# A change to a kernel

A Trainium2 kernel in raw Bass. Each change is traced through the code before it is run; then its result is given, and at the end why.

## The inputs

From the reference program:

~~~python
D_MODEL = 1024
BATCH = 1
SEQ = 256
DEPTH = 2
MEM_LEN = 256
MLA_HEADS = 8
MLA_NOPE = 64
MLA_ROPE = 32
MLA_V = 64
Q_LORA = 384
KV_LORA = 256
ROPE_THETA = 10000.0
Q_BLOCK = 128
HG_HEADS = 4
HG_KDIM = 128
HG_VDIM = 128
HG_CHUNK = 64
MEM_HEADS = 4
MEM_HDIM = 128
D_FF = 2816
N_BRANCH = 3
NORM_EPS = 1e-6
MLA_QK = MLA_NOPE + MLA_ROPE
HG_K = HG_HEADS * HG_KDIM
HG_V = HG_HEADS * HG_VDIM
MEM_W = MEM_HEADS * MEM_HDIM
IN_SPLITS = (Q_LORA, KV_LORA, MLA_ROPE, HG_K, HG_K, HG_V, HG_V, MEM_W, N_BRANCH * D_MODEL)
D_IN = sum(IN_SPLITS)
CHUNK = 64
MIX_WIDTH = D_MODEL
RWKV_HEADS = 8
RWKV_HEAD_DIM = 64
RWKV_WIDTH = RWKV_HEADS * RWKV_HEAD_DIM
DECAY_LORA = 64
ICL_LORA = 64
GATE_LORA = 128
RWKV_IN = 3 * RWKV_WIDTH + DECAY_LORA + ICL_LORA + GATE_LORA
RET_HEADS = 4
RET_QK_DIM = 64
RET_V_DIM = 128
RET_QK_WIDTH = RET_HEADS * RET_QK_DIM
RET_V_WIDTH = RET_HEADS * RET_V_DIM
RET_IN = 2 * RET_QK_WIDTH + 2 * RET_V_WIDTH
PROJ_WIDTH = RWKV_IN + RET_IN
LN_X_EPS = 64e-5
def setup_inputs(seed=0):
    out = dict(first_inputs(seed))
    for name, value in second_inputs(seed + 1).items():
        if name != "x":
            out[name + "_2"] = value
    return out
def setup_inputs(seed=0):
    import zlib
    import numpy as np
    out = dict(_drawn_inputs(seed))
    spreads = {}
    factors = {'q_lat_norm': 8.0,
     'kv_lat_norm': 6.675,
     'hg_out_norm': 3.937,
     'mem_norm': 8.0,
     'ffn2_norm': 2.922,
     'k_k_2': 3.215,
     'ln_x_b_2': 8.0}
    for name, (base, spread) in spreads.items():
        noise = np.random.default_rng([zlib.crc32(name.encode()), seed]).standard_normal(out[name].shape)
        drawn = base * np.exp(spread * noise) if base else spread * noise
        out[name] = __import__('jax').numpy.asarray(drawn.astype(out[name].dtype))
    for name, factor in factors.items():
        out[name] = (out[name] * factor).astype(out[name].dtype)
    return out
~~~

## The kernel

This version passes the check below. Parts that the changes do not touch are left out, as marked.

~~~python
from contextlib import ExitStack
import concourse.bass as bass
import numpy as np
from concourse import mybir
F32 = mybir.dt.float32
F32R = mybir.dt.float32r
BF16 = mybir.dt.bfloat16
I32 = mybir.dt.int32
U8 = mybir.dt.uint8
ALU = mybir.AluOpType
ACT = mybir.ActivationFunctionType
AX = mybir.AxisListType.X
P = 128
T = 256
TT = T // P
D = 1024
DC = D // P
DEPTH = 2
FF = 2816
FP = FF // T
EPS = 1e-6
SLOTS = 3
UNIT = 2048
MLA_H, NOPE, ROPE, MLA_V = 8, 64, 32, 64
QK = NOPE + ROPE
# ... lines 26 to 34 left out
STAGES = 3
# ... lines 36 to 40 left out
    def sem(self, name):
        if name not in self.sems:
            self.sems[name] = self.ctx.enter_context(self.nc.semaphore(name))
        return self.sems[name]
# ... lines 45 to 48 left out
    def after(self, eng, name, key=0):
# ... lines 50 to 58 left out
    parts, at, n = [], {}, 0
# ... lines 60 to 63 left out
        at[name] = (n, a.shape[1])
# ... lines 65 to 119 left out
VEC2 = [("ffn1_norm_2", 8), ("mix_norm_2", 8), ("ffn2_norm_2", 8), ("shift_mu_2", 14), ("w0_2", 4), ("a0_2", 4),
        ("k_k_2", 4), ("k_a_2", 4), ("r_k_2", 4), ("ln_x_w_2", 4), ("ln_x_b_2", 4),
        ("block_norm", 8)]
N1 = sum(n for _, n in VEC1)
N2 = sum(n for _, n in VEC2)
def columns(vec):
    at, n = {}, 0
    for name, rows in vec:
# ... lines 128 to 131 left out
def program(nc, ins, out, plan, counted, const_at):
    layer1_units = 2 * FFN_UNITS + MIX1_UNITS
    layer2_units = 2 * FFN_UNITS + MIX2_UNITS
    block2_unit = DEPTH * layer1_units
    all_units = block2_unit + DEPTH * layer2_units
    with ExitStack() as ctx:
        def sb(name, shape, dt=F32):
            return ctx.enter_context(nc.sbuf_tensor(name, shape, dt))
        sig = Signals(nc, ctx, plan, counted)
        sem, done, after = sig.sem, sig.done, sig.after
        raw = sb("raw", [P, SLOTS, UNIT])
        w_hi = sb("w_hi", [P, SLOTS, UNIT], F32R)
        w_lo = sb("w_lo", [P, SLOTS, UNIT], F32R)
        x = sb("x", [P, DC, T])
        xg_at = nc.sbuf_base
        x_hi = sb("x_hi", [P, DC, T], F32R)
        x_lo = sb("x_lo", [P, DC, T], F32R)
# ... lines 149 to 158 stand in the diff
        rope_sin = sb("rope_sin", [P, T])
# ... lines 160 to 166 stand in the diff
        def at(name, slot, shape, dt=F32):
            return nc.alloc_sbuf_tensor_at(name, [shape[0], *shape[1:]], dt, offset=base + int(slot * 4096))
        def over_x(name, slot, shape, dt=F32):
            return nc.alloc_sbuf_tensor_at(name, [shape[0], *shape[1:]], dt, offset=xg_at + int(slot * 4096))
        ps = ctx.enter_context(nc.psum_tensor("ps", [P, 8, 512], F32))
        def C(name):
            o, n = const_at[name]
            return cst[:, o:o + n]
        ident = C("ident")
        raw_full = [sem(f"raw_full{s}") for s in range(SLOTS)]
        hi_ready = sem("hi_ready")
        lo_ready = sem("lo_ready")
        unit_used = sem("unit_used")
# ... lines 180 to 185 stand in the diff
        sqrt_ready = sem("sqrt_ready")
        rms_ready = sem("rms_ready")
# ... lines 188 to 194 left out
        cur_ready = sem("cur_ready")
# ... lines 196 to 198 left out
        def split_hi(act, q, slot):
            act.wait_ge(raw_full[slot], q * 16 + 16)
            act.wait_ge(unit_used, q * 3 + slot + 1)
            nc.scalar.copy(w_hi[:, slot, :], raw[:, slot, :]).then_inc(hi_ready, 1)
        def split_lo(dve, q, slot):
            dve.wait_ge(hi_ready, q * 3 + slot + 1)
            nc.vector.tensor_tensor(w_lo[:, slot, :], raw[:, slot, :], w_hi[:, slot, :].bitcast(F32),
                                    ALU.subtract).then_inc(lo_ready, 1)
# ... lines 207 to 210 left out
        def mm3(out_ap, wh, wl, ah, al, first, last, moving_w=False):
            for n, (w, a) in enumerate(((wh, ah), (wh, al), (wl, ah))):
                l, r = (a, w) if moving_w else (w, a)
                mm = nc.tensor.matmul(out_ap, l, r, start=first and n == 0, stop=last and n == 2,
                                      skip_group_check=True)
# ... lines 216 to 269 stand in the diff
        tb = at("tb", 3, [P, 2, T])
        hid = at("hid", 3.5, [P, 2, T])
        h_hi = at("h_hi", 4, [P, 2, T], F32R)
        h_lo = at("h_lo", 4.5, [P, 2, T], F32R)
        rms2 = rms[:, :].unsqueeze(1).broadcast_to([P, 2, T])
        def pair(bank):
            return ps[:, bank, :].rearrange("p (a t) -> p a t", a=2)
        def ffn_sp(sp, q, w_in_a, w_in_b, w_out):
# ... lines 278 to 283 left out
            with sp.Fori(1, FP) as i:
                cols(q + i - 1, 2, w_in_a(i))
# ... lines 286 to 292 stand in the diff
            def high(i):
                act.wait_ge(h_done, f * FP + i + 1)
                nc.scalar.copy(h_hi[:, :, :], hid[:, :, :]).then_inc(hh_done, 1)
            nc.scalar.preload_act_table_set("silu_and_others")
            split_hi(act, q + 1, 0)
            silu(0)
            split_hi(act, q + 1, 1)
            high(0)
            with act.Fori(1, FP) as i:
                split_hi(act, q + i, 2)
                silu(i)
                split_hi(act, q + i + 1, 0)
# ... lines 305 to 311 stand in the diff
            def take_b(i, q_, slot):
                unit_done(dve, q_, slot)
                nc.vector.tensor_tensor(tb[:, :, :], pair(5), rms2, ALU.mult).then_inc(tb_done, 1)
                dve.wait_ge(tb_done, f * FP + i + 1)
                dve.wait_ge(silu_done, f * FP + i + 1)
                nc.vector.tensor_tensor(hid[:, :, :], silu_a[:, :, :], tb[:, :, :], ALU.mult).then_inc(h_done, 1)
            def low(i):
                dve.wait_ge(hh_done, f * FP + i + 1)
                nc.vector.tensor_tensor(h_lo[:, :, :], hid[:, :, :], h_hi[:, :, :].bitcast(F32),
                                        ALU.subtract).then_inc(hl_done, 1)
            dve.wait_ge(rms_ready, n + 1)
            split_lo(dve, q + 1, 0)
            take_a(0, q, 0)
            take_b(0, q, 1)
            split_lo(dve, q + 1, 1)
            low(0)
            with dve.Fori(1, FP) as i:
                take_a(i, q + i - 1, 2)
                split_lo(dve, q + i, 2)
                take_b(i, q + i, 0)
# ... lines 332 to 337 stand in the diff
                else:
                    unit_done(dve, q + FP - 1, 2)
# ... lines 340 to 345 stand in the diff
                for k in range(DC):
                    if first:
                        pe.wait_ge(xg_ready, n * 8 + k + 1)
                    for m in range(2):
                        o = k * T + m * P
                        last = mm3(ps[:, bank, m * T:(m + 1) * T], *tile3(slot, o, P), x_hi[:, k, :], x_lo[:, k, :],
                                   k == 0 and m == 0, k == DC - 1 and m == 1)
                last.then_inc(unit_used, 1)
            def output(q_, slot, i, final=False):
                unit_split(pe, q_, slot)
                pe.wait_ge(hl_done, f * FP + i + 1)
                for d in range(DC):
                    for k in range(2):
                        last = mm3(ps[:, d // 2, (d % 2) * T:(d % 2 + 1) * T], *tile3(slot, k * D + d * P, P),
# ... lines 360 to 365 left out
            for b in range(4):
                mm(ps[:, b, :], zero_w[:, :], zeros, True, False)
# ... lines 368 to 389 left out
        def prologue_pe(pe):
# ... lines 391 to 403 left out
            for p in range(DC // 2):
                pe.wait_ge(x_new, p + 1)
                for c in (2 * p, 2 * p + 1):
                    for tt in range(TT):
                        o = (c % 2) * T + tt * P
                        last = nc.tensor.transpose(ps[:, p, o:o + P], mem_rows[:, tt, c * P:(c + 1) * P], ident)
                last.then_inc(turned_mem, 1)
            for c in range(DC):
                pe.wait_ge(memsq_ready, c // 2 + 1)
                last = mm(ps[:, 5, 0:T], C("ones"), mem_sq[:, c, :], c == 0, c == DC - 1)
            last.then_inc(mem_sum, 1)
            pe.wait_ge(sem("zeroed"), 1)
        def prologue_act(act):
# ... lines 417 to 421 left out
            nc.scalar.activation(var[:, :], var[:, :], ACT.Sqrt).then_inc(mem_sqrt, 1)
# ... lines 423 to 429 left out
        def prologue_dve(dve):
            count = [0]
            def step(ins_):
                ins_.then_inc(pro, 1)
                count[0] += 1
# ... lines 435 to 440 stand in the diff
                nc.vector.tensor_copy(x[:, 2 * p:2 * p + 2, :], pair(p)).then_inc(x_new, 1)
            dve.wait_ge(turned_vec, 1)
            for n in range(3):
                step(nc.vector.tensor_copy(vec[:, VEC_AT[n]:VEC_AT[n] + ROWS[n]], ps[:, 4, n * P:n * P + ROWS[n]]))
# ... lines 445 to 448 left out
            nc.vector.tensor_scalar(var[:, :], ps[:, 5, 0:T], 1.0 / D, EPS, ALU.mult, ALU.add).then_inc(mem_var, 1)
            TS, TTo = nc.vector.tensor_scalar, nc.vector.tensor_tensor
            h0, h1 = (vec[:, l * N1 + COL1["hg_lower_bounds"]:][:, 0:HG_H] for l in range(DEPTH))
            p0, p1 = lb_tmp[:, 0, :], lb_tmp[:, 1, :]
            t2 = lb_tmp[:, 2, :]
            step(TTo(t2, h0, h1, ALU.max))
            step(TTo(p0, h0, t2, ALU.subtract))
            step(TTo(p1, h1, t2, ALU.subtract))
            dve.sem_inc(lb_ready, 1)
            dve.wait_ge(lb_ln, 1)
            step(TTo(t2, p0, p1, ALU.add))
            step(nc.vector.reciprocal(t2, t2))
            step(TTo(p0, p0, t2, ALU.mult))
            step(TTo(p1, p1, t2, ALU.mult))
            step(TTo(p1, p0, p1, ALU.add))
            for l, p in enumerate((p0, p1)):
                step(TTo(lb_small[:, l, :], p, p0, ALU.subtract))
            step(TS(lb_small[:, 6:8, :], lb_small[:, 0:2, :], -1.0, 1.0, ALU.mult, ALU.add))
            step(TS(lb_tmp[:, 0:2, :], lb_small[:, 0:2, :], 1e-19, None, ALU.max))
            step(TS(lb_tmp[:, 2:4, :], lb_small[:, 6:8, :], 1e-19, None, ALU.max))
            step(TS(lb_small[:, 2:4, :], lb_small[:, 0:2, :], 1e-19, -1e30, ALU.is_lt, ALU.mult))
            dve.sem_inc(lb_ready, 1)
            dve.wait_ge(lb_ln, 2)
            step(TTo(lb_small[:, 2:4, :], lb_small[:, 2:4, :], lb_tmp[:, 0:2, :], ALU.add))
# ... lines 473 to 492 left out
            dve.sem_inc(ang_ready, 1)
# ... lines 494 to 509 left out
        def V(ins_, key=None, then=False):
            own = vector_sig(ins_, key)
            if key is None or then:
                after(nc.vector, "vector_done", own)
# ... lines 514 to 521 left out
        def need(eng, **keys):
            for name, key in keys.items():
                for k in (key if isinstance(key, list) else [key]):
                    after(eng, name + "_done", k)
# ... lines 526 to 588 left out
        def mix1_sp(sp, l, n, q):
# ... lines 590 to 612 left out
            for b, name in enumerate(("w_o_mla", "w_o_hg", "w_o_mem")):
                for h in range(4):
                    unit(U_GATE[b] + h, from_w("w_in", D, O_GATE + b * D + h * 256, 256), DC, 256)
                for h in range(2):
                    unit(U_O[b] + h, from_w(name, 512, h * 512, 512), 4, 512)
            for h in range(4):
                unit(U_OUT + h, from_w("w_out", D, h * 256, 256), DC, 256)
        LEVELS = (1, 2, 4, 8, 16, 32, 64)
        def halves(t, h):
            v = t[:, :, :].rearrange("p a (b two h) -> p (a b) two h", two=2, h=h)
            nb = 4 * T // (2 * h)
            return v[:, :, 0, :], v[:, :, 1, :], v[:, :, 0, h - 1:h].broadcast_to([P, nb, h])
        def mix1_pool(pool, l, n, q):
            norm_pool(pool, n)
            need(pool, vector="g_cum")
            for lev, h in enumerate(LEVELS + (128,)):
# ... lines 629 to 635 left out
                if h == P:
                    G(nc.gpsimd.tensor_tensor(du, up_, C("ones").unsqueeze(1).broadcast_to([P, HG_H, P]), ALU.mult),
# ... lines 638 to 644 left out
                _, qu, _ = halves(hg_q, h)
                ol, ou, _ = halves(hg_kq, h)
# ... lines 647 to 653 stand in the diff
            split(4)
            nc.scalar.preload_act_table_set("silu_and_others")
# ... lines 656 to 664 left out
            A(nc.scalar.activation(c_all_r[:, :, :], c_all_r[:, :, :], ACT.Sqrt), "c_sqrt")
            nc.scalar.preload_act_table_set("natural_log_exp_and_others")
            for c in range(5):
                need(act, vector=("c_norm", c))
                o = (COL1["q_lat_norm"] + c) if c < 3 else (COL1["kv_lat_norm"] + c - 3)
                A(nc.scalar.activation(c_hi[:, c, :], c_all[:, c, :], ACT.Copy, scale=cur[:, o:o + 1]), ("c_hi", c))
            split(9)
            split(10)
            def values(h):
                unit_done(act, *uq_(q, U_HI + h))
                for tt in range(TT):
                    A(nc.scalar.activation(hg_v[:, tt, h * 256:(h + 1) * 256], ps[:, h, tt * T:(tt + 1) * T],
                                           ACT.Copy, scale=rms_col[:, tt:tt + 1]), ("hg_v", h, tt))
                split(11 + h)
            need(act, vector="z")
# ... lines 680 to 686 stand in the diff
            need(act, vector="ab_diff")
            A(nc.scalar.activation(hg_d[:, :, :], hg_d[:, :, :], ACT.Abs))
            A(nc.scalar.activation(hg_d[:, :, :], hg_d[:, :, :], ACT.Exp, scale=-1.0))
# ... lines 690 to 761 left out
            for b in range(3):
                for h in range(4):
# ... lines 764 to 768 left out
                    if b == 0 and h == 1:
                        need(act, vector="o_hg_var")
                        A(nc.scalar.activation(o_hg_r[:, :, :], o_hg_r[:, :, :], ACT.Sqrt), "o_hg_sqrt")
# ... lines 772 to 775 left out
                        high(range(4))
                if b == 0:
# ... lines 778 to 790 stand in the diff
                unit_done(dve, *uq_(q, j))
            TTo, TS, STT = nc.vector.tensor_tensor, nc.vector.tensor_scalar, nc.vector.scalar_tensor_tensor
            lbs = lb_small[:, :, :].rearrange("p (k l) h -> p k l h", l=DEPTH)
            V(nc.vector.tensor_copy(lb_cur[:, :, :].unsqueeze(2), lbs[:, 1:4, bass.ds(l, 1), :]), "lb_cur")
# ... lines 795 to 798 left out
            V(TTo(c_all[:, 4, :], ps[:, 2, 0:T], rms[:, :], ALU.mult))
            V(TTo(kr[0:QK, :], ps[0:QK, 2, T:2 * T], rms[0:QK, :], ALU.mult), "c_all")
# ... lines 801 to 810 left out
            V(TS(c_all_r[:, 0, :], ps[:, 6, 0:T], 1.0 / Q_LORA, EPS, ALU.mult, ALU.add))
            V(TS(c_all_r[:, 1, :], ps[:, 6, T:2 * T], 1.0 / KV_LORA, EPS, ALU.mult, ALU.add), "c_var")
            need(dve, scalar="c_sqrt")
            V(nc.vector.reciprocal(c_all_r[:, :, :], c_all_r[:, :, :]))
            for c in range(5):
                V(TTo(c_all[:, c, :], c_all[:, c, :], c_all_r[:, c // 3, :], ALU.mult), ("c_norm", c))
            for c in range(5):
                need(dve, scalar=("c_hi", c))
                o = (COL1["q_lat_norm"] + c) if c < 3 else (COL1["kv_lat_norm"] + c - 3)
                V(STT(out=c_lo[:, c, :], in0=c_all[:, c, :], scalar=cur[:, o:o + 1],
# ... lines 821 to 861 left out
            scale = QK ** -0.5
# ... lines 863 to 929 left out
            for b in range(3):
                for h in range(4):
# ... lines 932 to 938 left out
                    if b == 0 and h >= 2:
# ... lines 940 to 942 left out
                        V(nc.vector.reciprocal(half, half), ("o_hg_r", h), h == 3)
# ... lines 944 to 961 left out
                if b == 0:
# ... lines 963 to 965 left out
                    V(STT(out=o_hg[:, :, :], in0=o_hg[:, :, :], scalar=cur[:, o:o + 1], in1=hg_gate[:, :, :],
# ... lines 967 to 969 left out
            for h in range(4):
                if h:
                    split(40 + h)
# ... lines 973 to 978 stand in the diff
            started = set()
            for i in range(k):
                if first_wait:
                    first_wait(i)
                for off, o, bank in outs:
                    last = mm3(o, *tile3(s, i * width + off, P), rhs_hi[:, i, :], rhs_lo[:, i, :],
# ... lines 985 to 999 left out
        def keep_warm(k, bank):
            for _ in range(k):
                mm(ps[:, bank, :], zero_w[:, :], zeros)
        def cols2(bank):
            return [(0, ps[:, bank, 0:T], bank), (P, ps[:, bank, T:2 * T], bank)]
        def mix1_pe(pe, l, n, q):
            def w_in(j, bank):
                project(pe, q, j, 256, x_hi, x_lo, DC, 256, cols2(bank))
            project(pe, q, 0, 256, x_hi, x_lo, DC, 256, cols2(0),
                    first_wait=lambda i: pe.wait_ge(xg_ready, n * 8 + i + 1))
# ... lines 1010 to 1022 left out
            pe.wait_ge(var_ready, n + 1)
# ... lines 1024 to 1215 left out
        e_end = sb("e_end", [P, 4, NCH])
# ... lines 1217 to 1232 left out
        s_rk = [over_x("s_rk0", 0, [P, 8, P]), over_x("s_rk1", 1, [P, 8, P])]
        s_ak = [over_x("s_ak0", 2, [P, 8, P]), over_x("s_ak1", 3, [P, 8, P])]
# ... lines 1235 to 1240 left out
        state_new = at("state_new", 2.5, [P, 4, P])
        y_t = at("y_t", 5, [P, 4, T])
# ... lines 1243 to 1250 stand in the diff
            return cur[:, o:o + 1]
        def mix2_sp(sp, l, n, q):
            def w_in(j, c0):
                q_, s = uq_(q, j)
                ring_load(sp, q_, s, raw[:, s, :].rearrange("p (k n) -> p k n", k=DC),
                          ins["w_in_2"][bass.ds(l, 1), :, c0:c0 + 256].rearrange("o (k p) n -> p (o k) n", p=P))
# ... lines 1257 to 1262 left out
            sp.dma_start(raw[0:64, s, 0:512], ins["w_lora_up_2"][bass.ds(l, 1), :, :].rearrange(
                "o k n -> (o k) n")).then_inc(sem("ups_loaded"), 16)
            sp.dma_start(raw[64:P, s, 0:512], ins["a_lora_up_2"][bass.ds(l, 1), :, :].rearrange(
                "o k n -> (o k) n")).then_inc(sem("ups_loaded"), 16)
            ring_load(sp, q_, s, raw[:, s, 512:1024], ins["g_lora_up_2"][bass.ds(l, 1), :, :].rearrange(
# ... lines 1268 to 1270 left out
            for h in range(4):
                q_, s = uq_(q, U_OUT2 + h)
                ring_load(sp, q_, s, raw[:, s, :].rearrange("p (k n) -> p k n", k=DC),
                          ins["w_out_2"][bass.ds(l, 1), :, h * 256:h * 256 + 256].rearrange(
                              "o (k p) n -> p (o k) n", p=P))
        def mask8(name):
            return C(name).unsqueeze(1).broadcast_to([P, 8, P])
        def mix2_pool(pool, l, n, q):
            norm_pool(pool, n)
            def bcast(name):
                o = COL2[name]
                return cur[:, o:o + 4].unsqueeze(2).broadcast_to([P, 4, T])
# ... lines 1283 to 1293 left out
            for tt in range(TT):
                need(pool, vector=("n_low", tt))
                G(TT_(z_low[tt][:, :, :], n_low[tt][:, :, :], mask8("low1"), ALU.mult))
                G(TT_(z_low[tt][:, :, :], z_low[tt][:, :, :], mask8("ident"), ALU.add), ("z_low", tt))
            for i, h in enumerate(LEVELS2):
                for tt in range(TT):
                    need(pool, tensor=("w1", i - 1, tt) if i else ("rb", TT - 1), vector=("n_low", tt))
# ... lines 1301 to 1307 stand in the diff
                split(j)
# ... lines 1309 to 1313 left out
            A(nc.scalar.activation(la[:, 1, :], la[:, 1, :], ACT.Sigmoid))
            A(nc.scalar.copy(la_hi[:, :, :], la[:, :, :]), "la_hi")
# ... lines 1316 to 1322 stand in the diff
                    A(nc.scalar.activation(ret_v[:, tt, h * 256:(h + 1) * 256], ps[:, 2 + h, tt * T:(tt + 1) * T],
                                           ACT.Copy, scale=rms_col[:, tt:tt + 1]), ("ret_v", h, tt))
# ... lines 1325 to 1332 left out
            A(nc.scalar.activation(head_stat[0:8, :], head_stat[0:8, :], ACT.Sqrt), "kk_sqrt")
            need(act, vector="y")
            A(nc.scalar.activation(glog[:, :, :], decay[:, :, :], ACT.Abs))
            A(nc.scalar.activation(glog[:, :, :], glog[:, :, :], ACT.Exp, scale=-1.0))
# ... lines 1337 to 1341 left out
            A(nc.scalar.activation(e_ng[:, :, :], decay[:, :, :], ACT.Exp, scale=-1.0), "e_ng")
# ... lines 1343 to 1349 left out
            A(nc.scalar.activation(head_stat[0:8, :], head_stat[0:8, :], ACT.Sqrt), "o_ret_sqrt")
# ... lines 1351 to 1369 left out
            A(nc.scalar.copy(ret_hi[:, :, :], o_ret[:, :, :]), "ret_hi")
            need(act, vector="y_centred")
            A(nc.scalar.activation(y_sq[:, :, :], y_t[:, :, :], ACT.Square), "y_sq")
            need(act, vector="y_var")
            A(nc.scalar.activation(head_stat[0:8, :], head_stat[0:8, :], ACT.Sqrt), "y_sqrt")
# ... lines 1375 to 1387 stand in the diff
                unit_done(dve, *uq_(q, j))
# ... lines 1389 to 1508 left out
            for c in range(NCH):
# ... lines 1510 to 1512 left out
                if c < NCH - 1:
# ... lines 1514 to 1516 left out
                    V(TTo(state[:, :, :], state_new[:, :, :], e_end[:, :, c:c + 1].broadcast_to([P, 4, P]),
# ... lines 1518 to 1526 left out
            V(nc.vector.reciprocal(head_stat[0:8, :], head_stat[0:8, :]), "y_r")
# ... lines 1528 to 1537 left out
            for h in range(4):
                if h:
                    split(16 + h)
# ... lines 1541 to 1546 stand in the diff
            def naturals(src, bank, key):
                for tt in range(TT):
                    for f in range(4):
                        last = nc.tensor.transpose(ps[:, bank + tt, f * P:(f + 1) * P],
                                                   src[:, f, tt * P:(tt + 1) * P], ident)
                tensor_sig(last, key)
            def head_sums(kind, src, bank, key):
                for f in range(4):
                    last = mm(ps[0:8, bank, 0:T], C("sum_" + kind)[:, 8 * f:8 * f + 8], src[:, f, :], f == 0, f == 3)
                tensor_sig(last, key)
            def head_spread(bank, ready, key):
                need(pe, vector=ready)
                for f in range(4):
                    last = mm(ps[:, bank + f // 2, (f % 2) * T:(f % 2 + 1) * T],
                              C("spread")[0:8, f * P:(f + 1) * P], head_stat[0:8, :], f % 2 == 0, f % 2 == 1)
                tensor_sig(last, key)
            def output(h, chunks, wait=False):
                q_, s = uq_(q, U_OUT2 + h)
                unit_split(pe, q_, s)
                for c in chunks:
                    hi_, lo_ = (y_hi, y_lo) if c < 4 else (ret_hi, ret_lo)
                    if wait and c % 2 == 0:
                        need(pe, vector=("y_lo", c // 2))
                    for off, o, _ in cols2(h):
                        last = mm3(o, *tile3(s, c * 256 + off, P), hi_[:, c % 4, :], lo_[:, c % 4, :],
                                   c == 4 and off == 0, c == 3)
                if 3 in chunks:
                    last.then_inc(unit_used, 1)
            def w_in(j, bank):
                project(pe, q, j, 256, x_hi, x_lo, DC, 256, cols2(bank))
            project(pe, q, 0, 256, x_hi, x_lo, DC, 256, cols2(0),
                    first_wait=lambda i: pe.wait_ge(xg_ready, n * 8 + i + 1))
# ... lines 1579 to 1771 left out
        def vec_src(name, l, rows):
            a = ins[name]
            if l is None:
                return a.rearrange("(r p) -> r p", p=P)
            a = a[l]
            if len(a.shape) == 2:
# ... lines 1778 to 1780 left out
        ROWS = [DEPTH * N1, N2, N2]
        VEC_AT = [0, DEPTH * N1, DEPTH * N1 + N2]
        block_norm = [at_ + COL2["block_norm"] for at_ in VEC_AT[1:]]
        mid_stage = DEPTH * STAGES
        final_stage = mid_stage + 1 + DEPTH * STAGES
        block = ctx.enter_context(nc.Block())
        def layer_stage(blk, l, j):
            n = (mid_stage + 1 if blk else 0) + l * STAGES + j
            f = (blk * DEPTH + l) * 2 + (0 if j == 0 else 1)
            per = (layer2_units if blk else layer1_units) // 3
            mid = (MIX2_UNITS if blk else MIX1_UNITS) // 3
            q = l * per + (block2_unit // 3 if blk else 0) + (0, FFN_UNITS // 3, FFN_UNITS // 3 + mid)[j]
            return n, f, q
        def run(eng, ffn, mixer1, mixer2, between=None):
            for blk, mixer in ((0, mixer1), (1, mixer2)):
                if blk and between:
                    between()
                with eng.Fori(0, DEPTH) as l:
                    sig.block, sig.layer = blk, l
                    for j in range(STAGES):
                        n, f, q = layer_stage(blk, l, j)
                        if j == 1:
# ... lines 1803 to 1808 stand in the diff
        @block.sync
        def _(sp):
# ... lines 1811 to 1815 left out
            def ffn(sp, blk, l, j, n, f, q):
                if blk == 0:
                    w = ins[("w_ffn1_in", None, "w_ffn2_in")[j]]
                    wo = ins[("w_ffn1_out", None, "w_ffn2_out")[j]]
                    a = lambda i: w[bass.ds(l, 1), :, bass.ds(i * T, T)].rearrange("o (k p) n -> p (o k) n", p=P)
                    b = lambda i: w[bass.ds(l, 1), :, bass.ds(i * T + FF, T)].rearrange("o (k p) n -> p (o k) n", p=P)
                else:
                    pre = ("ffn1", None, "ffn2")[j]
                    wg, wu, wo = ins[f"{pre}_w_gate_2"], ins[f"{pre}_w_up_2"], ins[f"{pre}_w_down_2"]
                    a = lambda i: wg[bass.ds(l, 1), :, bass.ds(i * T, T)].rearrange("o (k p) n -> p (o k) n", p=P)
                    b = lambda i: wu[bass.ds(l, 1), :, bass.ds(i * T, T)].rearrange("o (k p) n -> p (o k) n", p=P)
                c = lambda i: wo[bass.ds(l, 1), bass.ds(i * T, T), :].rearrange("o (k p) n -> p (o k) n", p=P)
                ffn_sp(sp, q, a, b, c)
            run(sp, ffn, mix1_sp, mix2_sp)
            for s in range(SLOTS):
                ring_load(sp, all_units // 3, s, raw[:, s, :], ins["w_ffn1_out"][0, 0:256, :].rearrange(
# ... lines 1832 to 1835 left out
            sp.wait_ge(out_done, 16)
            for s in range(SLOTS):
# ... lines 1838 to 1845 stand in the diff
        @block.scalar
        def _(act):
            act.dma_start(cst[:, :], ins["constants"]).then_inc(ld, 16)
            act.dma_start(mask_rows[:, :], ins["hg_masks"]).then_inc(ld, 16)
            act.dma_start(pos_i[:, :], ins["positions"].broadcast_to([P, T])).then_inc(ld, 16)
            for tile, r, rows, name, l in vec_loads()[0::2]:
                act.dma_start(vecs[tile][r:r + rows, :], vec_src(name, l, rows)).then_inc(ld, 16)
            split_hi(act, 0, 0)
# ... lines 1854 to 1891 stand in the diff
            for c in range(DC):
                nc.vector.scalar_tensor_tensor(out=xn[:, c, :], in0=x[:, c, :], scalar=fg(c), in1=rms[:, :],
# ... lines 1894 to 1900 left out
        def _(pe):
            pe.sem_inc(unit_used, 3)
            prologue_pe(pe)
            def ffn(pe, blk, l, j, n, f, q):
                ffn_pe(pe, q, f, n)
            run(pe, ffn, mix1_pe, mix2_pe, lambda: norm_pe(pe, mid_stage))
            norm_pe(pe, final_stage)
            xn = at("xn_pe", 2, [P, DC, T])
            for tt in range(TT):
                for hf in range(2):
                    for c in range(4):
                        pe.wait_ge(sem("xn_ready"), hf * 4 + c + 1)
                        last = nc.tensor.transpose(ps[:, tt * 2 + hf, c * P:(c + 1) * P],
                                                   xn[:, hf * 4 + c, tt * P:(tt + 1) * P], ident)
# ... lines 1915 to 1936 left out
~~~

## The check

Each version is built for the chip and then run in the instruction-level simulator with its race detector on. The run must end, and the outputs must be finite and agree with the reference within bounds. A version can fail by a data race, a semaphore race, a deadlock, NaN or inf, wrong values, a read of memory that it has not written, or a refusal by the build. The simulator fills memory that was never written with NaN and refuses most reads of bytes that still belong to an earlier tile.

## Change 1, to the kernel above

~~~diff
--- before.py
+++ after.py
@@ -149,10 +149,9 @@
         rms = sb("rms", [P, T])
         rms_col = sb("rms_col", [P, TT])
         var = sb("var", [P, T])
-        var_col = sb("var_col", [P, TT])
         cst = sb("cst", [P, ins["constants"].shape[1]])
         hg_mask = sb("hg_mask", [P, 8, P], U8)
-        vec = sb("vec", [P, DEPTH * (N1 + N2)])
+        vec = sb("vec", [P, DEPTH * (N1 + N2) + N2])
         cur = sb("cur", [P, N2])
         memn = sb("memn", [P, DC, T])
         rope_cos = sb("rope_cos", [P, T])
@@ -160,7 +159,6 @@
         lb_small = sb("lb_small", [P, 8, HG_H])
         lb_tmp = sb("lb_tmp", [P, 4, HG_H])
         zero_w = sb("zero_w", [P, P], BF16)
-        zero_x = sb("zero_x", [P, T], BF16)
         base = (nc.sbuf_base + 31) // 32 * 32
         slots = (nc.sbuf_usable_end - base) // 4096
         arena = sb("arena", [P, slots * 1024 + (base - nc.sbuf_base) // 4])
@@ -180,6 +178,7 @@
         x_new = sem("x_new")
         xhi_ready = sem("xhi_ready")
         sq_ready = sem("sq_ready")
+        sq_summed = sem("sq_summed")
         xg_ready = sem("xg_ready")
         stats_done = sem("stats_done")
         var_ready = sem("var_ready")
@@ -216,54 +215,47 @@
             return mm
         def mm(out_ap, l, r, first=True, last=True):
             return nc.tensor.matmul(out_ap, l, r, start=first, stop=last, skip_group_check=True)
-        zeros = zero_x[:, :].unsqueeze(1).broadcast_to([P, 2, T])
+        zeros = zero_w[:, :].unsqueeze(1).broadcast_to([P, 4, P])
         def tile3(slot, off, width):
             return w_hi[:, slot, off:off + width], w_lo[:, slot, off:off + width]
-        sq = at("sq", 0, [P, DC, T])
-        def norm_act(act, n, gain, q):
-            for p in range(DC // 2):
-                act.wait_ge(x_new, n * 4 + p + 1)
-                if gain is None and p == 0:
-                    act.sem_inc(xhi_ready, DC)
-                for c in (2 * p, 2 * p + 1) if gain else ():
-                    nc.scalar.activation(x_hi[:, c, :], x[:, c, :], ACT.Copy,
-                                         scale=gain(c)).then_inc(xhi_ready, 1)
-            if gain:
-                split_hi(act, q, 2)
-            act.wait_ge(var_ready, n + 1)
-            nc.scalar.activation(var[:, :], var[:, :], ACT.Sqrt)
-            nc.scalar.activation(var_col[:, :], var_col[:, :], ACT.Sqrt).then_inc(sqrt_ready, 1)
-        def norm_pool(pool, n):
-            for p in range(DC // 2):
-                pool.wait_ge(x_new, n * 4 + p + 1)
-                nc.gpsimd.tensor_tensor(sq[:, 2 * p:2 * p + 2, :], x[:, 2 * p:2 * p + 2, :],
-                                        x[:, 2 * p:2 * p + 2, :], ALU.mult).then_inc(sq_ready, 1)
-        def norm_dve(dve, n, gain, q):
-            if gain is None:
-                dve.wait_ge(xhi_ready, n * 8 + 8)
-                dve.sem_inc(xg_ready, DC)
-            for c in range(DC) if gain else ():
+        sq = at("sq", 0, [P, DC // 2, 2, T])
+        def x_hi_act(act, n, p, gain):
+            act.wait_ge(x_new, n * 4 + p + 1)
+            for c in (2 * p, 2 * p + 1):
+                nc.scalar.activation(x_hi[:, c, :], x[:, c, :], ACT.Copy, scale=gain(c)).then_inc(xhi_ready, 1)
+        def x_lo_dve(dve, n, p, gain):
+            for c in (2 * p, 2 * p + 1):
                 dve.wait_ge(xhi_ready, n * 8 + c + 1)
                 nc.vector.scalar_tensor_tensor(out=x_lo[:, c, :], in0=x[:, c, :], scalar=gain(c),
                                                in1=x_hi[:, c, :].bitcast(F32), op0=ALU.mult,
                                                op1=ALU.subtract).then_inc(xg_ready, 1)
+        def norm_act(act, n, q):
+            if q is not None:
+                split_hi(act, q, 2)
+            act.wait_ge(var_ready, n + 1)
+            nc.scalar.activation(var[:, :], var[:, :], ACT.Sqrt).then_inc(sqrt_ready, 1)
+        def norm_pool(pool, n):
+            for p in range(DC // 2):
+                pool.wait_ge(x_new, n * 4 + p + 1)
+                nc.gpsimd.tensor_tensor(sq[:, p, :, :], x[:, 2 * p:2 * p + 2, :], x[:, 2 * p:2 * p + 2, :],
+                                        ALU.mult).then_inc(sq_ready, 1)
+                if p:
+                    pool.wait_ge(sq_ready, n * 4 + p + 1)
+                    if p > 1:
+                        pool.wait_ge(sq_summed, n * 3 + p - 1)
+                    nc.gpsimd.tensor_tensor(sq[:, 0, :, :], sq[:, 0, :, :], sq[:, p, :, :],
+                                            ALU.add).then_inc(sq_summed, 1)
+        def norm_dve(dve, n, q):
             dve.wait_ge(stats_done, n + 1)
-            nc.vector.tensor_scalar(var[:, :], ps[:, 6, 0:T], 1.0 / D, EPS, ALU.mult, ALU.add)
-            nc.vector.tensor_scalar(var_col[:, :], ps[:, 6, T:T + TT], 1.0 / D, EPS, ALU.mult,
-                                    ALU.add).then_inc(var_ready, 1)
-            if gain:
+            nc.vector.tensor_scalar(var[:, :], ps[:, 6, 0:T], 1.0 / D, EPS, ALU.mult, ALU.add).then_inc(var_ready, 1)
+            if q is not None:
                 split_lo(dve, q, 2)
             dve.wait_ge(sqrt_ready, n + 1)
-            nc.vector.reciprocal(rms[:, :], var[:, :])
-            nc.vector.reciprocal(rms_col[:, :], var_col[:, :]).then_inc(rms_ready, 1)
+            nc.vector.reciprocal(rms[:, :], var[:, :]).then_inc(rms_ready, 1)
         def norm_pe(pe, n):
-            pe.wait_ge(sq_ready, n * 4 + 4)
-            for c in range(DC):
-                mm(ps[:, 6, 0:T], C("ones"), sq[:, c, :], c == 0, False)
-            for tt in range(TT):
-                for c in range(DC):
-                    last = mm(ps[:, 6, T + tt:T + tt + 1], sq[:, c, tt * P:(tt + 1) * P], C("ones")[:, 0:1],
-                              False, tt == TT - 1 and c == DC - 1)
+            pe.wait_ge(sq_summed, n * 3 + 3)
+            for a in range(2):
+                last = mm(ps[:, 6, 0:T], C("ones"), sq[:, 0, a, :], a == 0, a == 1)
             last.then_inc(stats_done, 1)
         ta = at("ta", 2, [P, 2, T])
         silu_a = at("silu_a", 2.5, [P, 2, T])
@@ -286,7 +278,7 @@
                 cols(q + i, 0, w_in_b(i))
                 rows(q + i, 1, w_out(i - 1))
             rows(q + FP - 1, 2, w_out(FP - 1))
-        def ffn_act(act, q, f):
+        def ffn_act(act, q, f, n, gain, gain_at):
             def silu(i):
                 act.wait_ge(ta_done, f * FP + i + 1)
                 nc.scalar.activation(silu_a[:, :, :], ta[:, :, :], ACT.Silu).then_inc(silu_done, 1)
@@ -305,7 +297,11 @@
                 unit_done(act, q + i, 1)
                 high(i)
                 split_hi(act, q + i + 1, 1)
-        def ffn_dve(dve, q, f, n):
+            if gain_at is not None:
+                act.wait_ge(cur_ready, gain_at)
+            for p in range(DC // 2):
+                x_hi_act(act, n + 1, p, gain)
+        def ffn_dve(dve, q, f, n, gain, gain_src, gain_at):
             def take_a(i, q_, slot):
                 unit_done(dve, q_, slot)
                 nc.vector.tensor_tensor(ta[:, :, :], pair(4), rms2, ALU.mult).then_inc(ta_done, 1)
@@ -332,6 +328,9 @@
                 split_lo(dve, q + i + 1, 0)
                 low(i)
                 split_lo(dve, q + i + 1, 1)
+            if gain_at is not None:
+                nc.vector.tensor_copy(cur[:, 0:gain_src.shape[1]], gain_src).then_inc(cur_ready, 1)
+                dve.wait_ge(cur_ready, gain_at)
             for p in range(DC // 2):
                 if p < 3:
                     dve.wait_ge(ffn_out, f * 3 + p + 1)
@@ -340,6 +339,7 @@
                 nc.vector.scalar_tensor_tensor(out=x[:, 2 * p:2 * p + 2, :], in0=pair(p), scalar=0.5,
                                                in1=x[:, 2 * p:2 * p + 2, :], op0=ALU.mult,
                                                op1=ALU.add).then_inc(x_new, 1)
+                x_lo_dve(dve, n + 1, p, gain)
         def ffn_pe(pe, q, f, n):
             def hidden(q_, slot, bank, first=False):
                 unit_split(pe, q_, slot)
@@ -435,6 +435,7 @@
                 dve.wait_ge(pro, count[0])
             dve.wait_ge(sem("raw_clear"), 1)
             dve.wait_ge(ld, 16 * N_LD)
+            step(nc.vector.memset(vec[:, DEPTH * (N1 + N2):], 0.0))
             step(nc.vector.tensor_copy(hg_mask[:, :, :], mask_rows[:, :].rearrange("p (l n) -> p l n", l=8)))
             for p in range(DC // 2):
                 dve.wait_ge(turned_x, p + 1)
@@ -647,7 +648,7 @@
                 G(nc.gpsimd.tensor_tensor(ol, dl, kl, ALU.mult))
                 G(nc.gpsimd.tensor_tensor(ou, du, qu, ALU.mult), ("kq", lev))
         def mix1_act(act, l, n, q):
-            norm_act(act, n, gain_of(0, 1), q)
+            norm_act(act, n, q)
             def split(j):
                 split_hi(act, *uq_(q, j))
             split(3)
@@ -680,7 +681,7 @@
             A(nc.scalar.activation(hg_d[:, :, :], g_cum[:, :, :], ACT.Abs))
             A(nc.scalar.activation(hg_d[:, :, :], hg_d[:, :, :], ACT.Exp, scale=-1.0))
             A(nc.scalar.activation(hg_d[:, :, :], hg_d[:, :, :], ACT.Ln, bias=1.0), "ln1")
-            act.wait_ge(rms_ready, n + 1)
+            need(act, vector="rms_col")
             values(0)
             need(act, vector="log_k")
             A(nc.scalar.activation(hg_k[:, :, :], hg_k[:, :, :], ACT.Exp), "hg_k_exp")
@@ -778,13 +779,21 @@
                     need(act, vector="o_hg_out")
                     A(nc.scalar.copy(oh_hi[:, :, :], o_hg[:, :, :]), "oh_hi")
             high(range(4, DC))
-            for j in (41, 42, 43):
-                split(j)
+            for p in range(DC // 2):
+                if p < 3:
+                    split(41 + p)
+                x_hi_act(act, n + 1, p, gain_of(0, 2))
         def rms_n(k):
             return rms[:, :].unsqueeze(1).broadcast_to([P, k, T])
+        col_tmp = at("col_tmp", 18, [P, TT, P])
+        def rms_columns():
+            V(nc.vector.tensor_tensor(col_tmp[:, :, :], rms[:, :].rearrange("p (a t) -> p a t", a=TT),
+                                      ident.unsqueeze(1).broadcast_to([P, TT, P]), ALU.mult))
+            V(nc.vector.tensor_reduce(rms_col[:, :], col_tmp[:, :, :], AX, ALU.add), "rms_col")
         def mix1_dve(dve, l, n, q):
-            norm_dve(dve, n, gain_of(0, 1), q)
+            norm_dve(dve, n, q)
             dve.wait_ge(rms_ready, n + 1)
+            rms_columns()
             def split(j):
                 split_lo(dve, *uq_(q, j))
             def used(j):
@@ -973,6 +982,7 @@
                 used(U_OUT + h)
                 nc.vector.tensor_tensor(x[:, 2 * h:2 * h + 2, :], pair(4 + h), x[:, 2 * h:2 * h + 2, :],
                                         ALU.add).then_inc(x_new, 1)
+                x_lo_dve(dve, n + 1, h, gain_of(0, 2))
         def project(pe, q, j, cols, rhs_hi, rhs_lo, k, width, outs, first_wait=None):
             q_, s = uq_(q, j)
             unit_split(pe, q_, s)
@@ -1243,8 +1253,8 @@
         y_sq = at("y_sq", 7, [P, 4, T])
         y_hi = at("y_hi", 17, [P, 4, T], F32R)
         y_lo = at("y_lo", 18, [P, 4, T], F32R)
-        ret_hi = over_x("ret_hi", 2, [P, 4, T], F32R)
-        ret_lo = over_x("ret_lo", 3, [P, 4, T], F32R)
+        ret_hi = at("ret_hi", 15, [P, 4, T], F32R)
+        ret_lo = at("ret_lo", 6, [P, 4, T], F32R)
         head_stat = var
         def c2(name, c):
             o = COL2[name] + c
@@ -1301,7 +1311,7 @@
                     G(nc.gpsimd.tensor_tensor(n_off[tt][:, :, :], n_low[tt][:, :, :], mask8(f"low{h}"), ALU.mult),
                       ("n_off", i, tt))
         def mix2_act(act, l, n, q):
-            norm_act(act, n, gain_of(1, 1), q)
+            norm_act(act, n, q)
             def split(j):
                 split_hi(act, *uq_(q, j))
             for j in range(3, 9):
@@ -1316,7 +1326,7 @@
             split(10)
             act.wait_ge(sem("ups_loaded"), l * 32 + 32)
             split(11)
-            act.wait_ge(rms_ready, n + 1)
+            need(act, vector="rms_col")
             for h in range(2):
                 unit_done(act, *uq_(q, U_RV + h))
                 for tt in range(TT):
@@ -1375,13 +1385,16 @@
             for b in range(2):
                 need(act, vector=("y_out", b))
                 A(nc.scalar.copy(y_hi[:, 2 * b:2 * b + 2, :], y_t[:, 2 * b:2 * b + 2, :]), ("y_hi", b))
-            for j in (17, 18, 19):
-                split(j)
+            for p in range(DC // 2):
+                if p < 3:
+                    split(17 + p)
+                x_hi_act(act, n + 1, p, gain_of(1, 2))
         def heads8(b):
             return ps[:, b:b + 2, :].rearrange("p b (h t) -> p (b h) t", t=P)
         def mix2_dve(dve, l, n, q):
-            norm_dve(dve, n, gain_of(1, 1), q)
+            norm_dve(dve, n, q)
             dve.wait_ge(rms_ready, n + 1)
+            rms_columns()
             def split(j):
                 split_lo(dve, *uq_(q, j))
             def used(j):
@@ -1541,6 +1554,7 @@
                 used(U_OUT2 + h)
                 nc.vector.tensor_tensor(x[:, 2 * h:2 * h + 2, :], pair(h), x[:, 2 * h:2 * h + 2, :],
                                         ALU.add).then_inc(x_new, 1)
+                x_lo_dve(dve, n + 1, h, gain_of(1, 2))
         def heads4(b):
             return ps[:, b, :].rearrange("p (h t) -> p h t", t=P)
         def mix2_pe(pe, l, n, q):
@@ -1803,6 +1817,8 @@
                             mixer(eng, l, n, q)
                         else:
                             ffn(eng, blk, l, j, n, f, q)
+        def cur_at(blk):
+            return 2 + blk * (DEPTH + 1)
         def gain_of(blk, j):
             o = (COL2 if blk else COL1)[("ffn1_norm", "mix_norm", "ffn2_norm")[j]]
             return lambda c: cur[:, o + c:o + c + 1]
@@ -1838,8 +1854,7 @@
                 sp.wait_ge(raw_full[s], (all_units // 3 + 1) * 16)
         @block.gpsimd
         def _(pool):
-            nc.gpsimd.memset(zero_w[:, :], 0.0)
-            nc.gpsimd.memset(zero_x[:, :], 0.0).then_inc(sem("zeroed"), 1)
+            nc.gpsimd.memset(zero_w[:, :], 0.0).then_inc(sem("zeroed"), 1)
             run(pool, lambda pool, blk, l, j, n, f, q: norm_pool(pool, n), mix1_pool, mix2_pool,
                 lambda: norm_pool(pool, mid_stage))
             norm_pool(pool, final_stage)
@@ -1854,38 +1869,53 @@
             split_hi(act, 0, 1)
             prologue_act(act)
             def ffn(act, blk, l, j, n, f, q):
-                if j == 0:
-                    act.wait_ge(cur_ready, l + 1 + blk * DEPTH)
-                norm_act(act, n, gain_of(blk, j), q)
-                ffn_act(act, q, f)
-            run(act, ffn, mix1_act, mix2_act, lambda: norm_act(act, mid_stage, None, None))
-            qe = all_units // 3
-            norm_act(act, final_stage, lambda c: vec[:, block_norm[1] + c:block_norm[1] + c + 1], qe)
+                norm_act(act, n, q)
+                ffn_act(act, q, f, n, gain_of(blk, (j + 1) % STAGES), l + cur_at(blk) if j else None)
+            act.wait_ge(cur_ready, 1)
+            for p in range(DC // 2):
+                x_hi_act(act, 0, p, gain_of(0, 0))
+            def between():
+                norm_act(act, mid_stage, None)
+                act.wait_ge(cur_ready, DEPTH + 2)
+                for p in range(DC // 2):
+                    x_hi_act(act, mid_stage + 1, p, gain_of(1, 0))
+            run(act, ffn, mix1_act, mix2_act, between)
+            norm_act(act, final_stage, None)
+            for s in range(2, SLOTS):
+                split_hi(act, all_units // 3, s)
         @block.vector
         def _(dve):
             dve.sem_inc(lo_ready, 3)
             nc.vector.memset(raw[:, :, :], 0.0).then_inc(sem("raw_clear"), 1)
             prologue_dve(dve)
             def ffn(dve, blk, l, j, n, f, q):
-                if j == 0:
-                    off, w = ((0, N1), (DEPTH * N1, N2))[blk]
-                    nc.vector.tensor_copy(cur[:, 0:w], vec[:, bass.ds(l * w + off, w)]).then_inc(cur_ready, 1)
-                    dve.wait_ge(cur_ready, l + 1 + blk * DEPTH)
-                norm_dve(dve, n, gain_of(blk, j), q)
-                ffn_dve(dve, q, f, n)
+                off, w = ((0, N1), (DEPTH * N1, N2))[blk]
+                norm_dve(dve, n, q)
+                ffn_dve(dve, q, f, n, gain_of(blk, (j + 1) % STAGES), vec[:, bass.ds(l * w + (off + w), w)],
+                        l + cur_at(blk) if j else None)
+            nc.vector.tensor_copy(cur[:, 0:N1], vec[:, 0:N1]).then_inc(cur_ready, 1)
+            dve.wait_ge(cur_ready, 1)
+            for p in range(DC // 2):
+                x_lo_dve(dve, 0, p, gain_of(0, 0))
             def between():
-                norm_dve(dve, mid_stage, None, None)
+                dve.wait_ge(xg_ready, mid_stage * DC + DC)
+                nc.vector.tensor_copy(cur[:, 0:N2], vec[:, DEPTH * N1:DEPTH * N1 + N2]).then_inc(cur_ready, 1)
+                norm_dve(dve, mid_stage, None)
                 dve.wait_ge(rms_ready, mid_stage + 1)
+                dve.wait_ge(cur_ready, DEPTH + 2)
                 for c in range(DC):
                     o = block_norm[0] + c
                     ins_ = nc.vector.scalar_tensor_tensor(out=x[:, c, :], in0=x[:, c, :], scalar=vec[:, o:o + 1],
                                                           in1=rms[:, :], op0=ALU.mult, op1=ALU.mult)
                     if c % 2:
                         ins_.then_inc(x_new, 1)
+                for p in range(DC // 2):
+                    x_lo_dve(dve, mid_stage + 1, p, gain_of(1, 0))
             run(dve, ffn, mix1_dve, mix2_dve, between)
-            qe = all_units // 3
             fg = lambda c: vec[:, block_norm[1] + c:block_norm[1] + c + 1]
-            norm_dve(dve, final_stage, fg, qe)
+            norm_dve(dve, final_stage, None)
+            for s in range(2, SLOTS):
+                split_lo(dve, all_units // 3, s)
             dve.wait_ge(rms_ready, final_stage + 1)
             xn = at("xn", 2, [P, DC, T])
             xn_ready, out_rows_ready, turned = sem("xn_ready"), sem("out_rows_ready"), sem("out_turned")
~~~

### Trace

1. The diff in order.
   - `var_col` and `zero_x` go, and `vec` grows by N2 columns.
   - New semaphore `sq_summed`. `zeros` becomes a view of `zero_w`, and `sq` becomes [P,4,2,256].
   - The x_hi/x_lo work moves out of `norm_act`/`norm_dve` into `x_hi_act`/`x_lo_dve`, called at the end of the preceding stage. Pool folds the squares, and PE sums two [P,256] halves into bank 6.
   - The ffn functions gain `gain`, `gain_src`, `gain_at`, and a copy into `cur` with `cur_ready`.
   - The prologue memsets the `vec` tail.
   - Both mixers interleave splits with x_hi/x_lo. `rms_columns` is new, with `col_tmp` at slot 18.
   - `ret_hi`/`ret_lo` move from the x_lo bytes to slots 15 and 6.
   - The prologue, mid and final drivers are rewritten, with `cur_at`.

2. Space. Removed: 8 + 512 = 520 bytes per partition. Added: N2 columns. VEC2 sums to 8+8+8+14+7*4+8 = 74, so 296 bytes. The space shrinks, and `slots` cannot fall.

3. `zeros`. [P,4,128] has 512 columns, as [P,2,256] had, for `ps[:, b, :]`. The pool memset of `zero_w` now carries `zeroed`, and PE waits for it in `prologue_pe`. Legal and written.

4. Pool folding, stage n.
   - p=0 gives sq_ready 4n+1 with no add.
   - p=1 waits 4n+2 and adds, giving sq_summed 3n+1.
   - p=2 waits sq_ready 4n+3 and sq_summed 3n+1, giving 3n+2. p=3 waits 3n+2 and gives 3n+3.
   - PE waits `n * 3 + 3`. Every in-place read of `sq[:, 0]` follows a wait for its writer, and an element stays in its own partition, so the Trainium skill's warning about Q7 cores does not bite.
   - The next stage's `sq[:, 0]` write needs x_new of stage n+1, which follows stats_done of n. The sum of eight chunks equals the old one.

5. `cur_ready` values.
   - The initial copy gives 1. Block 0 copies only at j=2: l=0 gives 2 and l=1 gives 3, against `l + 2`.
   - `between` gives 4, against `DEPTH + 2` = 4.
   - Block 1 gives 5 and 6, against `l + cur_at(1)` = l+5. All agree.

6. `gain_src` bounds.
   - Block 0, l=1 reads columns 2*N1 to 3*N1, which hold second-block vectors. The product is finite and goes into an x_hi that the mid stage never multiplies.
   - Block 1, l=1 reads from 2*N1+2*N2 for N2 columns, exactly the new tail. Its writer is `memset(vec[:, DEPTH * (N1 + N2):], 0.0)` under `step`, completed before. No NaN arises.

7. Could overwriting `cur` race with its readers? In ffn j=2, ACT last read `cur` for the x_hi of this same stage. DVE waited on xhi_ready for each chunk, so those reads are complete. DVE's own x_lo reads signalled xg_ready, PE's unit 0 consumed them, and DVE later waits unit_done. In `between` nothing like that lies in the path, and `dve.wait_ge(xg_ready, mid_stage * DC + DC)` supplies it: 6*8+8 = 56, and stages 0 to 6 give 7*8 = 56. The new bytes are read only after `cur_ready` waits. Closed.

8. x_new and xhi_ready. The prologue gives 4 and 8, and every stage end adds 4 and 8. At mid, stage 6 needs 28 and holds 28. The `between` scaling adds 4 on odd c, giving 32 for stage 7. In-place changes to `x` meet no stage-6 reader: Pool's squares finished before stats_done, ACT's copies before xg_ready 56.

9. Mixer tail: can the interleaving deadlock?
   - ACT runs split 41, x_hi pair 0, split 42, x_hi pair 1, split 43, pairs 2 and 3.
   - DVE runs add 0, x_lo pair 0, split 41, add 1, x_lo pair 1, split 42, and so on.
   - ACT's split 41 waits for raw data and the slot's previous unit, 38, which DVE's `used(U_OUT)` also awaits. x_hi pair 0 then waits add 0, already issued. DVE's split 41 waits ACT's split 41, already past.
   - PE's unit 41 needs both splits of 41, and neither needs unit 41. Split 42 needs unit 39 used, and 39 was split earlier. No cycle. Mix2 with 17, 18, 19 has the same shape.

10. PSUM: xg_ready now rises before all banks are evacuated. Can the next stage's PE hit a bank still being read?
   - After an ffn, pairs 0 to 3 are banks 0 to 3, and the mixer's unit 0 goes to bank 0. xg_ready n*8+1 comes from x_lo of chunk 0, whose chain passes x_hi, then x_new, then the completed read of bank 0. Banks 1 to 3 are touched after unit 0, whose i=7 wait needs all four adds.
   - After mix1, pairs are banks 4 to 7 and the ffn's first hidden product goes to bank 4 (`pair(4)` in `take_a`), evacuated first. Bank 5 comes after unit 0.
   - Bank 6 for the statistics follows sq_summed 3n+3, hence all four x_new, of which bank 7 is the last read.
   - After mix2 the pairs are banks 0 to 3 and the hidden product is in bank 4. No collision.

11. SBUF hazards of early x_hi/x_lo.
   - In ffn, PE's hidden reads precede its output matmuls; MATMULs complete in order, and the add waits on them.
   - In mix2, x_lo pair 0 is written while a later output unit still reads `ret_hi`/`ret_lo`. These formerly stood at over_x 2 and 3, which are x_lo's two 4096-byte slots, so the early write would have destroyed them. The move to slots 15 and 6 removes that.
   - `s_rk`/`s_ak`, over x_hi and x_lo, feed earlier work that precedes the output products.
   - Visible neighbours are y_t at 5, y_sq at 7, y_hi at 17, y_lo at 18. Other occupants of 15 and 6 are in left-out lines.

12. `rms_columns`.
   - `rms` holds the same row in every partition because of the ones matmul. Times the identity and summed along the free axis it yields rms[p, tt*128+p], the old `rms_col`.
   - DVE waits `rms_ready` first. The keyless `V` waits for its own completion before the reduce. ACT's `values` and the ret_v copies now use `need(act, vector="rms_col")`.
   - Operands are fp32 in SBUF, a free-axis reduction, which VectorE can do. Identity zeros times a finite rms give zero.
   - col_tmp takes 1 KiB of slot 18, known to exist from y_lo, whose last reads lie before the intervening ffn. The mix1 occupant is left out.

13. Norm core. ACT Sqrt on `var` alone signals sqrt_ready, and DVE reciprocal signals rms_ready. PE's `var_ready` wait before reusing bank 6 still covers the sole read of it. At the end, both split loops cover slot 2, matching the old `qe` split. ACT's final norm needs var_ready, which DVE gives before any split wait. No cycle.

14. Weighing. No printed line yields a fault. The riskiest visible access is PE's early start on partly evacuated banks, closed by the per-chunk `xg_ready` waits and `sq_summed` at 3n+3. The remaining doubt is the new occupancy of slots 15, 6 and 18, where a hidden tile could give a race or wrong values. The forecast is a pass.

Verdict before the run: it passes the check (chance of passing: 77 in 100).

### Result

The version passed the check. It also gave the right result on a Trainium2 chip.

## Why change 1 passed

A near version failed with a data race:

~~~text
RaceCondition: Single-core race (core 0)
WRITE(cur) without proper synchronization with prior op READ(cur) which is DVE instruction #813, but this WRITE is only synchronized with DVE instructions through #812.
[cut]
~~~

From that version to this one:

~~~diff
--- before.py
+++ after.py
@@ -1899,4 +1899,5 @@
                 x_lo_dve(dve, 0, p, gain_of(0, 0))
             def between():
+                dve.wait_ge(xg_ready, mid_stage * DC + DC)
                 nc.vector.tensor_copy(cur[:, 0:N2], vec[:, DEPTH * N1:DEPTH * N1 + N2]).then_inc(cur_ready, 1)
                 norm_dve(dve, mid_stage, None)
~~~

The riskiest spot is the copy into `cur` at the head of `between`. The stage before it, n = 5, ends with `x_lo_dve(dve, n + 1, p, gain)`, whose DVE instructions read `cur` through `scalar=gain(c)` and raise `xg_ready`. The next DVE write to `cur` is `nc.vector.tensor_copy(cur[:, 0:N2], ...)`.

Without a wait, nothing printed orders the last of those reads before that write. The near version reports exactly this: the write follows DVE #813, which reads `cur`, and is synchronized only through #812. #813 is likely the x_lo instruction of chunk 6; the message does not name it.

The added line waits for `mid_stage * DC + DC` = 6*8 + 8 = 56. `xg_ready` gains 8 in each of stages 0 to 6, so 56 needs all of them. ACT's reads are covered too, because each x_lo waits on `xhi_ready`.

The copy in `ffn_dve` has no such line. There the reads pass through PE's `xg_ready` waits and DVE's wait for the finished unit.

The deciding rule comes from the message: program order on DVE does not count as synchronization for a write after a read. The Trainium skill's VectorE page measures the read-after-write case only. The near version on a chip: not run.

The trace in hindsight. The forecast was right. Step 7 decided it: it asked whether the new write to `cur` could race with its readers, separated the ffn copy from the one in `between`, and recounted 56 against seven stages of 8. Steps 9, 11 and 12 rested partly on left-out lines: the unit numbering and the other tenants of slots 15, 6 and 18. The simulator pass settles the doubt over those slots for the checker. The chip run gave the right result, but does not prove that no hazard exists there. Step 14 ranked PE's early start on the banks as riskiest, while the near failure lay in the access of step 7.

To carry over. When reads of a shared table move to the end of the previous stage, check each later overwrite of that table for a wait that covers the last read, even on the same engine, and count the semaphore value through that stage.
